# A change to a kernel

A Trainium2 kernel in raw Bass. Each change is traced through the code before it is run; then its result is given, and at the end why.

## The inputs

From the reference program:

~~~python
D_MODEL = 1024
BATCH = 1
SEQ = 512
DEPTH = 1
MEM_LEN = 256
HEAD_DIM = 64
ATTN_WIDTH = D_MODEL // 2
N_Q_HEADS = ATTN_WIDTH // HEAD_DIM
N_KV_HEADS = N_Q_HEADS // 4
Q_PER_KV = N_Q_HEADS // N_KV_HEADS
WINDOW = 128
BLOCK = 128
CONV_CH = D_MODEL // 4
CONV_WIDTH = 31
MEM_WIDTH = D_MODEL // 4
N_MEM_HEADS = MEM_WIDTH // HEAD_DIM
MIX_WIDTH = ATTN_WIDTH + CONV_CH + MEM_WIDTH
ROPE_THETA = 500000.0
ROPE_DIM = HEAD_DIM // 4
D_FF = 256 * math.ceil(8 * D_MODEL / 3 / 256)
EPS = 1e-6
Q_COLS = N_Q_HEADS * HEAD_DIM
KV_COLS = N_KV_HEADS * HEAD_DIM
GLU_COLS = 2 * CONV_CH
MQ_COLS = N_MEM_HEADS * HEAD_DIM
IN_COLS = Q_COLS + 2 * KV_COLS + GLU_COLS + MQ_COLS
SPLITS = [Q_COLS, Q_COLS + KV_COLS, Q_COLS + 2 * KV_COLS, Q_COLS + 2 * KV_COLS + GLU_COLS]
DEPTH_2 = 2
N_MIXERS = 2
N_HEADS = 16
N_KV_HEADS_2 = 4
GROUP = N_HEADS // N_KV_HEADS_2
IDX_HEADS = 8
IDX_DIM = 64
TOPK_MAX = 256
Q_BLOCK = 128
ROPE_THETA_2 = 10000.0
CONV_WIDTH_2 = 3
NORM_EPS = 1e-6
def setup_inputs(seed=0):
    out = dict(first_inputs(seed))
    for name, value in second_inputs(seed + 1).items():
        if name != "x":
            out[name + "_2"] = value
    return out
def setup_inputs(seed=0):
    import zlib
    import numpy as np
    out = dict(_drawn_inputs(seed))
    spreads = {}
    factors = {'g_q': 7.972,
     'g_k': 7.877,
     'sinks': 64.0,
     'b_dw': 3.859,
     'g_conv_ln': 2.918,
     'b_conv_ln': 8.0,
     'g_mem': 8.0,
     'g_mq': 8.0,
     'g_mk': 8.0,
     'norm1_g_2': 4.602,
     'norm2_g_2': 7.299,
     'attn_q_norm_g_2': 8.0,
     'attn_k_norm_g_2': 8.0,
     'idx_k_ln_g_2': 8.0,
     'idx_k_ln_b_2': 8.0}
    for name, (base, spread) in spreads.items():
        noise = np.random.default_rng([zlib.crc32(name.encode()), seed]).standard_normal(out[name].shape)
        drawn = base * np.exp(spread * noise) if base else spread * noise
        out[name] = __import__('jax').numpy.asarray(drawn.astype(out[name].dtype))
    for name, factor in factors.items():
        out[name] = (out[name] * factor).astype(out[name].dtype)
    return out
~~~

## The kernel

This version passes the check below. Parts that the changes do not touch are left out, as marked.

~~~python
from contextlib import ExitStack
import math
import numpy as np
import concourse.bass as bass
from concourse import mybir
ALU = mybir.AluOpType
ACT = mybir.ActivationFunctionType
F32 = mybir.dt.float32
F32R = mybir.dt.float32r
BF16 = mybir.dt.bfloat16
I32 = mybir.dt.int32
AX_X = mybir.AxisListType.X
P = 128
T = 512
D = 1024
KC = D // P
FF = 2816
FC = FF // P
M = 256
TT = T // P
MT = M // P
# ... lines 22 to 32 left out
CONV_A = 31
# ... lines 34 to 65 left out
    def at(self, key):
        assert self.keys[self.given] == key, (key, self.keys[self.given])
        self.given += 1
        return self.sem
def build(nc, A, out):
    ctx = ExitStack()
    with ctx:
# ... lines 73 to 91 left out
        (matsA, _, qnA, ropA, memx, mh_hi, mh_lo, qA, kA, vA, mq, mk, mv, _, glu, conv, sig, pA, pTA, hsA, hrA,
         ident16A, mask16A, qscA, qnsA, osbA) = stage_memory([
            ("matsA", NMATS, F32), ("roomA", 2 * P, F32), ("qnA", 2 * T, F32), ("ropA", 2 * T, F32), ("memx", KC * M, F32), ("mh_hi", KC * M, F32R), ("mh_lo", KC * M, F32R),
            ("qA", 4 * T, F32), ("kA", T, F32), ("vA", TT * 2 * HV, F32), ("mq", 2 * T, F32), ("mk", 2 * M, F32),
            ("mv", 2 * MT * 2 * HV, F32), ("roomA2", 2 * T, F32), ("glu", 2 * (PAD_A + T), F32),
            ("conv", 2 * T, F32), ("sig", T, F32), ("pA", 4 * M, F32),
            ("pTA", 4 * M, F32), ("hsA", 2 * T, F32), ("hrA", T, F32),
            ("ident16A", P, BF16), ("mask16A", 2 * P, BF16), ("qscA", 64, F32), ("qnsA", 64, F32), ("osbA", 4 * P, F32)])
        _, outA_lo, outA_hi = stage_memory([("under_outA", 4 * P, F32), ("outA_lo", KC * T, F32R), ("outA_hi", KC * T, F32R)])
        (matsB, _, qB, kB, vB, qi, ki, _, dmask, score, relu, pB, pTB, qnB, hsB, hrB, ropB, kraw,
         ident16B, mask16B, qscB, qnsB, osbB) = \
            stage_memory([
                ("matsB", NMATS, F32), ("roomB", 2 * P, F32), ("qB", 8 * T, F32), ("kB", 2 * T, F32), ("vB", TT * 4 * HV, F32),
                ("qi", 4 * T, F32), ("ki", T, F32), ("roomB2", 2 * T, F32), ("dmask", 9 * P, BF16),
                ("score", 9 * P, F32), ("relu", 2 * T, F32), ("pB", 4 * T, F32),
                ("pTB", 4 * T, F32), ("qnB", 2 * T, F32), ("hsB", 2 * T, F32), ("hrB", T, F32), ("ropB", 2 * T, F32),
# ... lines 108 to 134 left out
        def chunk(t, k, width=T):
            return t[:, k * width:(k + 1) * width]
# ... lines 137 to 144 left out
        PAIRS_A = [("win", j, b) for j in range(4) for b in range(TT)] + [("mem", j, b) for j in range(2) for b in range(TT)]
        PAIRS_B = [("dsa", j, b) for b in range(TT) for j in range(8)]
        TILES_A = ["g0", "a0", "kA", "g1", "a1", "vA", "qA0", "qA1", "qA2", "qA3", "mq0", "mq1",
                   "mk0", "mk1", "mv0", "mv1"]
        TILES_B = ["ki", "wi", "qi0", "qi1", "qi2", "qi3", "vB0", "vB1", "kB0", "kB1"] + [f"qB{t}" for t in range(8)]
        first_job, at = {}, 0
        for stage, count in (("ffn0", UP_JOBS + DOWN_JOBS), ("mixA", len(TILES_A)), ("outA", KC),
                             ("ffn1", UP_JOBS + DOWN_JOBS), ("mixB", len(TILES_B)), ("outB", KC),
# ... lines 153 to 187 left out
        h_lo_done = sem("h_lo_done")
# ... lines 189 to 217 left out
        def has_norm(t):
            return t[:2] in ("kA", "qA", "mq", "mk", "kB", "qB", "ki")
        def has_rope(t):
            return t[:2] in ("kA", "qA", "kB", "qB", "ki", "qi")
        def is_token_major(t):
            return t[:2] in ("vA", "mv", "vB", "wi")
        def is_query(t):
            return t[:2] in ("qA", "mq", "qB")
        HEADS = [t for t in TILES_A + TILES_B if has_norm(t) or has_rope(t)]
        NORMS = [t for t in HEADS if has_norm(t) and not is_query(t)]
        SQUARES = [t for t in HEADS if has_norm(t)]
        SCALED = [t for t in HEADS if is_query(t) or t[:2] == "qi"]
        def step_of_rope(t):
            if t == "ki":
                return 6
            at = (TILES_A if t in TILES_A else TILES_B).index(t)
# ... lines 234 to 237 left out
        ROPES = [t for tiles in (TILES_A, TILES_B) for m in range(len(tiles) + 4) for t in ropes_at(tiles, m)]
# ... lines 239 to 241 left out
        h_scaled = Marks(sem("h_scaled"), SCALED)
# ... lines 243 to 249 left out
        h_sin = Marks(sem("h_sin"), ROPES)
# ... lines 251 to 254 left out
        def before_in_ring(t):
            mine, n = ring_of(t)
            return mine[n - 2] if n >= 2 else None
        def straight(t):
            if t in RINGED:
# ... lines 260 to 265 stand in the diff
        def rot_sem(t):
            if t in RINGED:
                n = ring_of(t)[1]
                return rot_ring[n % 2 + (0 if t in TILES_A else 2)], 64 * (n // 2 + 1)
            return rot_key[t], 64
        def norm_columns(t, which):
            n = [u for u in NORMS if (u in TILES_A) == (t in TILES_A)].index(t)
            hr, count = (hrA if t in TILES_A else hrB), (2 * MT if t[:2] == "mk" else 2 * TT)
            return hr[:, which * 64 + n * 8:which * 64 + n * 8 + count]
        evac = Marks(sem("evac"), [t for t in TILES_A + TILES_B if is_token_major(t) or t == "ki" or t[0] == "g"])
        TURNED = [t for t in TILES_A + TILES_B if is_token_major(t)]
        v_turned = Marks(sem("v_turned"), TURNED)
        v_done = Marks(sem("v_done"), TURNED)
        def tile_bank(t):
            if t in TILES_B:
                return bank(TILES_B.index(t) % 4)
            m = TILES_A.index(t)
            return bank({0: 0, 1: 1, 2: 3, 3: 5}.get(m, (m + 1) % 2))
        def turn_bank(t):
            return bank(6) if t in TILES_A else tile_bank(t)
        def features_of(t):
            if t == "vA":
                return sig[:, :]
            if t[:2] == "mv":
                return sig[:, int(t[2]) * M:(int(t[2]) + 1) * M]
            return relu[0:8, 0:T] if t == "wi" else chunk(pB, int(t[2]))
        glu_done = Marks(sem("glu_done"), ["a0", "a1"])
        QUERIES = [t for t in TILES_A if is_query(t)], [t for t in TILES_B if is_query(t)]
        PAIRS = PAIRS_A + PAIRS_B
        HALVES = [pair + (half,) for pair in PAIRS for half in range(2)]
        GROUPS = [("a", n) for n in range(len(PAIRS_A) // 2)] + [("b", n) for n in range(len(PAIRS_B) // 2)]
        def keys_of(pair):
            return {"win": P if pair[2] == 0 else 2 * P, "mem": M, "dsa": (pair[2] + 1) * P}[pair[0]]
# ... lines 299 to 326 left out
        u_pt_act = Marks(sem("u_pt_act"), [p for p in PAIRS if not kept_by_dve(p)])
# ... lines 328 to 332 left out
        o_out = Marks(sem("o_out"), GROUPS)
# ... lines 334 to 336 left out
        G_ORDER = GROUPS[:len(PAIRS_A) // 2] + ["c0", "c1"] + GROUPS[len(PAIRS_A) // 2:]
        g_hi = Marks(sem("g_hi"), G_ORDER)
        g_lo = Marks(sem("g_lo"), G_ORDER)
        IDX = [(b, h) for b in range(1, TT) for h in range(8)]
        i_score = Marks(sem("i_score"), IDX)
        i_relu = Marks(sem("i_relu"), IDX)
        i_sum = Marks(sem("i_sum"), IDX)
        TOPS = []
        for b in range(1, TT):
# ... lines 346 to 354 stand in the diff
        def index_step(m):
            return index_slot(m, 0) + index_slot(m, 1)
        starts = {1: 0, 2: 2 * P, 3: 5 * P}
        TAB = ["ang", "turns", "whole", "r1p", "r1", "r2p", "r2", "r3p", "r3", "clamp"]
        d_conv = Marks(sem("d_conv"), [(t, c) for c in range(2) for t in range(CONV_A)])
        d_misc = Marks(sem("d_misc"),
                       ["g0_scaled", "a0_scaled", "onesA", "ident16A", "mask16A", "mem_rstd"] +
# ... lines 362 to 364 left out
        a_misc = Marks(sem("a_misc"),
                       ["sink8", ("tabA", "sin"), ("tabA", "abs"), ("tabA", "cos"), "mem_std", "mem_hi", "stdA",
                        "conv_sq0", "conv_sq1", "conv_std", "conv_y0", "conv_y1",
                        ("tabB", "sin"), ("tabB", "abs"), ("tabB", "cos"), "stdB"])
# ... lines 369 to 382 left out
        def after(eng, marks, key):
            eng.wait_ge(marks.sem, marks.value[key])
# ... lines 385 to 389 left out
        def _(sp):
            def load(first, i, step, src):
                slot, width = first % RING, src.shape[-1]
                sp.wait_ge(w_lo_done, i * step + (first + 1))
                sp.dma_start(w_raw[:, slot * WT:slot * WT + width], src).then_inc(w_in[slot], 16)
            def tile_of(w, n):
                return A[w][bass.ds(n, 1), :, :].rearrange("a p n -> (a p) n")
            def up_tile(n, i, s):
                load(first_job[f"ffn{n}"] + s, i, 4, tile_of(f"{('gate', 'up')[s % 2]}{n}", i * 2 + s // 2))
            def ffn(n):
# ... lines 400 to 403 left out
                with sp.Fori(1, FC // 2) as i:
                    for s in range(4):
                        up_tile(n, i, s)
                with sp.Fori(0, KC) as j:
                    for s in range(4):
                        load(J + UP_JOBS + s, j, 4,
                             A[f"down{n}"][bass.ds(j, 1), :, DOWN_CUTS[s] * P:DOWN_CUTS[s + 1] * P]
                             .rearrange("a p n -> (a p) n"))
            def project(stage, count):
                J = first_job[stage]
                with sp.Fori(0, count // 4) as i:
                    for s in range(4):
                        load(J + s, i, 4, tile_of(WEIGHTS[stage], i * 4 + s))
            sp.dma_start(cols[:, :], A["cols"]).then_inc(consts_in, 16)
            for k in range(KC):
                if k < 2:
                    up_tile(0, 0, k)
                sp.dma_start(chunk(x, k), A["x"][k]).then_inc(x_in[k], 16)
# ... lines 422 to 424 left out
            sp.dma_start(identity[:, :], A["mats"][:, 0:P]).then_inc(identity_in, 16)
            def swap_halves(t):
                if t in TILES_A:
                    sp.wait_ge(swaps_cleared, 1)
                if t in RINGED:
# ... lines 430 to 435 stand in the diff
                        after(sp, h_sin, "ki")
                half = 8 if t in TILES_A else HD // 2
                for head in range(0, P, HD):
                    for to, of in ((head, head + half), (head + half, head)):
                        sp.dma_start(turned(t)[to:to + half, :], straight(t)[of:of + half, :]).then_inc(rot_sem(t)[0], 16)
            def mixer(tiles, mix, last, weights):
                J = first_job[mix]
                for j in range(len(tiles) + KC):
                    if j < len(tiles):
                        width = KC * 8 if tiles[j] == "wi" else WT
                        if tiles is TILES_B and j in (4, 5):
                            after(sp, shift_acc, (3, j - 4, KC - 1))
                        load(J + j, 0, 4, A[weights][j, :, 0:width])
                    else:
                        load(J + j, 0, 4, A[WEIGHTS[last]][j - len(tiles)])
# ... lines 451 to 456 left out
            mixer(TILES_B, "mixB", "outB", "w_mix_b")
# ... lines 458 to 461 left out
            for j in range(KC):
                sp.wait_ge(x_done, 8 * 7 + j + 1)
                sp.dma_start(out[j], chunk(x, j)).then_inc(out_done, 16)
            sp.wait_ge(out_done, 16 * KC)
        @block.gpsimd
        def _(pool):
            def ada_load(n, piece):
                pool.wait_ge(ada_sum_done, n * 8 + (2 * piece + 2))
                src = A["ada_w"][bass.ds(n, 1), :, piece * 2 * ADA:(piece + 1) * 2 * ADA]
# ... lines 471 to 486 left out
            def tables(which, positions, freq, turn):
                pool.wait_ge(ada_sum_done, 8 * ADA_PER_FFN * turn + 4)
                if turn == 2:
                    after(pool, h_roped, "qA3")
                pool.dma_start(tab_one.bitcast(I32), A[positions]).then_inc(pos_in, 16)
                pool.wait_ge(pos_in, 16 * turn)
                def did(step):
                    return g_misc.at((which, step))
                def stands(step):
                    after(pool, g_misc, (which, step))
# ... lines 497 to 503 left out
                for part, step, before in ((PI_A, "r1", "whole"), (PI_B, "r2", "r1"), (PI_C, "r3", "r2")):
                    stands(before)
                    pool.tensor_scalar(tab_sin, tab_two, part, None, ALU.mult).then_inc(did(step + "p"), 1)
                    stands(step + "p")
                    pool.tensor_tensor(tab_one, tab_one, tab_sin, ALU.subtract).then_inc(did(step), 1)
# ... lines 509 to 516 left out
            pool.memset(pA[:, T:2 * T], 0.0).then_inc(swaps_cleared, 1)
            pool.dma_start(memx[:, :], A["mem"]).then_inc(stage_in, 16)
            pool.dma_start(matsA[:, :], A["mats"]).then_inc(stage_in, 16)
            def halve_memory(part, done, before):
                after(pool, g_misc, before)
                pool.tensor_tensor(qA[:, 0:part * M], qA[:, 0:part * M], qA[:, part * M:2 * part * M], ALU.add)\
# ... lines 523 to 534 stand in the diff
                    after(pool, a_misc, "mem_hi")
                    for k in range(4):
                        low = pool.tensor_tensor(chunk(mh_lo, k), chunk(memx, k), f32(chunk(mh_hi, k)), ALU.subtract)
                    low.then_inc(mem_low, 1)
            after(pool, h_roped, "qA3")
# ... lines 540 to 544 left out
            pool.dma_start(matsB[:, :], A["mats"]).then_inc(stage_in, 16)
            for j in range(LEAD, len(TILES_B) + KC):
                split(first_job["mixB"] + j)
            after(pool, h_roped, "qB7")
            ada_steps(2)
        @block.tensor
        def _(pe):
            def product(ready, dest, pairs, first, last):
                for n, ((s_hi, s_lo), (m_hi, m_lo)) in enumerate(pairs):
# ... lines 554 to 557 left out
                    mm = pe.matmul(dest, s_lo, m_hi, start=False, stop=last and n == len(pairs) - 1)
# ... lines 559 to 562 left out
            def take(first, i=0, step=4):
                pe.wait_ge(w_lo_done, i * step + (first + 1 + RING))
# ... lines 565 to 585 left out
            def first_two(js, n, pairs=1):
# ... lines 587 to 594 left out
                for pair in range(pairs):
                    last = pair == pairs - 1
                    take(js + 2 * pair + 1)
                    for k in range(KC):
# ... lines 599 to 607 left out
                        if (pair, k) == TOTAL_AT.get(n):
                            norm_total(n)
                        if (pair, k) == SPREAD_AT.get(n):
                            norm_spread(n)
            def ffn(n):
                J = first_job[f"ffn{n}"]
                N = 2 * n
                def up(i, modulation, first=False, normed_first=None):
                    if first:
                        first_two(J, N, RAW_PAIRS.get(N, 1))
                    if normed_first == 0:
                        pe.wait_ge(hid_done, i * 2 + (n * FC + 1))
                        take(J + 1, i)
                        for k in range(KC):
                            pe.wait_ge(h_lo_done, N * KC + k + 1)
# ... lines 623 to 626 left out
                    for s in range(2 * RAW_PAIRS.get(N, 1) if first else 2 if normed_first == 0 else 0, 4):
# ... lines 628 to 630 left out
                        ready = (lambda k: pe.wait_ge(h_lo_done, N * KC + k + 1)) if s == normed_first else None
# ... lines 632 to 641 left out
                def down(i):
                    for s in range(8):
                        tile, part = s // 4, s % 4
                        js = J + UP_JOBS + s
                        pe.wait_ge(hid_lo_done, n * FC + DOWN_CUTS[part + 1] + 2)
                        if part == 0:
                            pe.wait_ge(x_done, i * 2 + (8 * (2 * n + 1) + tile - 1))
                        take(js, i, 8)
                        c0, c1 = DOWN_CUTS[part], DOWN_CUTS[part + 1]
                        product(None, bank(4 + tile),
                                [(weights(js, c - c0), (chunk(hid_hi, c), chunk(hid_lo, c))) for c in range(c0, c1)],
                                part == 0, part == 3).then_inc(job_done, 1)
# ... lines 654 to 688 left out
            def freed(tiles, m):
                if m < 4:
                    return
                t = tiles[m - 4] if tiles is TILES_B else tiles[{4: 1, 5: 0}.get(m, m - 2)]
                if is_token_major(t):
                    after(pe, v_done if tiles is TILES_B else evac, t)
# ... lines 695 to 698 left out
                elif is_query(t) or t[:2] == "qi":
                    after(pe, h_scaled, t)
                else:
                    after(pe, h_gained, t)
            def tile_job(tiles, stage, m, n_norm, between):
# ... lines 704 to 706 left out
                ready = (lambda k: pe.wait_ge(h_lo_done, n_norm * KC + k + 1)) if m == 2 else None
# ... lines 708 to 711 left out
                for k in range(KC):
                    if ready:
                        ready(k)
                    if mem:
                        mm = product(None, dest[:, 0:M], [(weights(js, k), (chunk(mh_hi, k, M), chunk(mh_lo, k, M)))],
# ... lines 717 to 725 left out
            def turn_tile(tiles, m):
# ... lines 727 to 731 left out
                rows, blocks = (8 if t == "wi" else P), (MT if t[:2] == "mv" else TT)
# ... lines 733 to 736 left out
            def head_sum(t, mats):
                after(pe, h_sq, t)
                n = h_sq.value[t] - 1
                hs = hsA if mats is matsA else hsB
                if is_query(t):
                    if t == "qB0":
                        after(pe, h_std, "kB1")
                    if t == "qA0":
                        after(pe, a_misc, "mem_std")
# ... lines 746 to 756 left out
                for b in range(MT if t[:2] == "mk" else TT):
# ... lines 758 to 761 left out
            def head_spread(t):
# ... lines 763 to 768 left out
                    after(pe, h_normed, h_normed.keys[h_normed.value[t] - 2])
                rstd = norm_columns(t, 1)
                for b in range(MT if t[:2] == "mk" else TT):
                    for half in range(2):
                        mm = pe.matmul(bank(5)[half * HD:(half + 1) * HD, b * P:(b + 1) * P],
# ... lines 774 to 782 stand in the diff
                        score(pairs[u])
                    if 2 <= u < len(pairs) + 2:
                        turn(pairs[u - 2])
                    if 3 <= u < len(pairs) + 3:
                        values(pairs[u - 3])
                    if u >= 5 and u % 2 == 1:
                        group_turn(group_of(pairs[u - 4]))
                    sums(u)
# ... lines 791 to 808 left out
            def pair_turn(pair, p, width, mats):
                X, n = PAIRS.index(pair), keys_of(pair)
                if X >= 1:
                    kept_before(PAIRS[X - 1])
                for half, to in enumerate(turned_places(pair)):
                    after(pe, u_exp, pair + (half,))
                    at = (2 * (X % 2) + half) * width
                    for c in range(n // P):
                        mm = pe.transpose(to[:, c * P:(c + 1) * P], p[:, at + c * P:at + (c + 1) * P], mats[:, 0:P])
                mm.then_inc(u_turned.at(pair), 1)
# ... lines 819 to 839 left out
            def group_turn(group):
                G = GROUPS.index(group)
                osb, mats = (osbA, matsA) if group[0] == "a" else (osbB, matsB)
# ... lines 843 to 854 left out
            pe.wait_ge(stage_in, 32)
            def betweenA(m, part):
                if part == 0 and m >= 2 and TILES_A[m - 2] in h_normed.value:
                    head_spread(TILES_A[m - 2])
                if part == 0 and is_token_major(TILES_A[m - 1]):
# ... lines 860 to 866 stand in the diff
                                       start=True, stop=True)
                    mm.then_inc(p_misc.at("mem_total"), 1)
                if part == 1 and m == 7:
                    after(pe, d_misc, "mem_rstd")
                    after(pe, h_normed, "kA")
                    for q in range(MT):
                        mm = pe.matmul(bank(5)[:, q * P:(q + 1) * P], hrA[:, 64 + 40 + q:64 + 41 + q].to_broadcast([P, P]),
# ... lines 874 to 878 left out
            def sumsA(u):
# ... lines 880 to 884 left out
                if u == 5:
                    after(pe, a_misc, "conv_sq1")
# ... lines 887 to 891 left out
                if u == len(PAIRS_A) + 2:
                    out_chunk("outA", 0, oA_hi, oA_lo, ("a", 1), True)
                    after(pe, d_misc, "conv_rstd")
                    for b in range(TT):
                        mm = pe.matmul(bank(5)[:, b * P:(b + 1) * P],
                                       hrA[:, 64 + 32 + b:64 + 32 + b + 1].to_broadcast([P, P]), identity[:, :],
# ... lines 898 to 901 left out
            def scoreA(pair):
                kind, j, b = pair
                if PAIRS_A.index(pair) == 1:
# ... lines 905 to 907 left out
                if b == 0 and kind == "mem":
                    after(pe, h_normed, f"mk{j}")
                    after(pe, h_scaled, f"mq{j}")
                    after(pe, v_done, f"mv{j}")
                if kind == "win":
                    n, lo = (P, 0) if b == 0 else (2 * P, (b - 1) * P)
                    pair_score(pair, lambda rows: qA[rows, j * T + b * P:j * T + (b + 1) * P],
                               lambda rows: kA[rows, lo:lo + n], ident16A[:, :], mask16A[:, 2 * P - n:2 * P])
                else:
                    pair_score(pair, lambda rows: mq[rows, j * T + b * P:j * T + (b + 1) * P],
                               lambda rows: mk[rows, j * M:(j + 1) * M], None, None)
            def valuesA(pair):
                kind, j, b = pair
                if kind == "win":
                    pair_values(pair, pTA, M, lambda half: [vA[:, (2 * q + half) * HV:(2 * q + half + 1) * HV]
                                                            for q in ([b] if b == 0 else [b - 1, b])])
                else:
# ... lines 925 to 932 stand in the diff
            out_chunk("outA", 5, oA_hi, oA_lo, "c1", last=True)
            out_rest("outA", 2, oA_hi, oA_lo)
            ffn(1)
            first_two(first_job["mixB"], 3)
            pe.wait_ge(stage_in, 48)
            def index_pair(pair):
                I = IDX.index(pair[0])
# ... lines 940 to 949 left out
            def betweenB(m, part):
                if part == 0 and m == 5:
                    head_spread("ki")
                if part == 0 and TILES_B[m - 2] in h_normed.value and m > 4:
                    head_spread(TILES_B[m - 2])
                if part == 0 and m == 3:
                    after(pe, evac, "ki")
                    pe.matmul(bank(6), matsB[:, P:2 * P], kraw[:, :], start=True, stop=True)\
                        .then_inc(p_misc.at("ki_total"), 1)
                if part == 1 and m == 3:
                    turn_tile(TILES_B, 1)
                if part == 0 and is_token_major(TILES_B[m - 1]) and m > 2:
                    turn_tile(TILES_B, m - 1)
                if part == 0 and has_norm(TILES_B[m - 1]):
                    head_sum(TILES_B[m - 1], matsB)
                if part == 0 and m == 4:
                    head_sum("ki", matsB)
                if index_slot(m, part):
                    index_pair(index_slot(m, part))
            for m in range(2, len(TILES_B)):
                tile_job(TILES_B, "mixB", m, 3, betweenB)
            betweenB(len(TILES_B), 0)
            def scoreB(pair):
                _, j, b = pair
                n = (b + 1) * P
                if b == 0:
                    after(pe, h_roped, f"qB{j}")
# ... lines 977 to 979 left out
                pair_score(pair, lambda rows: qB[rows, j * T + b * P:j * T + (b + 1) * P],
                           lambda rows: kB[rows, (j // 4) * T:(j // 4) * T + n], ident16B[:, :],
                           dmask[:, at:at + n] if b else mask16B[:, P:2 * P])
            def valuesB(pair):
                _, j, b = pair
                pair_values(pair, pTB, T, lambda half: [vB[:, ((j // 4) * 2 * TT + 2 * q + half) * HV:
                                                           ((j // 4) * 2 * TT + 2 * q + half + 1) * HV]
                                                        for q in range(b + 1)])
            def sumsB(u):
                if u == len(PAIRS_B) + 2:
# ... lines 990 to 998 stand in the diff
            ffn(2)
            J = first_job["mixC"]
            role_done = (c_done, z_done, y_done)
            first_two(J, 5)
            for i in range(2):
                for q in range(0 if i else 2, 12):
                    ready = (lambda k: pe.wait_ge(h_lo_done, 5 * KC + k + 1)) if (i, q) == (0, 2) else None
# ... lines 1006 to 1012 left out
        def _(act):
            def split(first, i, step):
                slot = first % RING
                act.wait_ge(w_in[slot], i * (16 * step // RING) + 16 * (first // RING + 1))
                act.wait_ge(job_done, i * step + (first + 1))
                act.activation(chunk(w_hi, slot, WT), chunk(w_raw, slot, WT), ACT.Copy).then_inc(w_hi_done, 1)
            def lead(first, i=0, step=4):
                if first + LEAD < JOBS or step > 4:
                    split(first + LEAD, i, step)
# ... lines 1022 to 1048 left out
            def tables(which, sign):
                after(act, g_misc, (which, "clamp"))
                act.activation(tab_sin, tab_one, ACT.Sin, scale=sign).then_inc(a_misc.at((which, "sin")), 1)
                act.activation(tab_two, tab_one, ACT.Abs).then_inc(a_misc.at((which, "abs")), 1)
                after(act, a_misc, (which, "abs"))
                act.activation(tab_cos, tab_two, ACT.Sin, bias=tiny[:, 1:2], scale=-1.0)\
                    .then_inc(a_misc.at((which, "cos")), 1)
            def ffn(n, shift, next_gain=None):
                norm(2 * n, shift)
                J = first_job[f"ffn{n}"]
                def up(i, first=False):
                    for s in range(4):
# ... lines 1061 to 1069 left out
                        elif first and s % 2 == 0 and u < RAW_PAIRS.get(2 * n, 0):
# ... lines 1071 to 1114 left out
            def head_square(t, hs, src=None):
                n = h_sq.value[t] - 1
                W = M if t[:2] == "mk" else T
# ... lines 1118 to 1120 left out
            def head_scale(t, gain, dest):
                if t in RINGED and before_in_ring(t):
                    after(act, h_sin, before_in_ring(t))
                act.activation(dest, tile_bank(t), ACT.Copy, scale=gain).then_inc(h_scaled.at(t), 1)
            def head_gain(t, gain, dest):
                if t == "kB0":
                    after(act, v_turned, "vB1")
                W = M if t[:2] == "mk" else T
                act.activation(dest, tile_bank(t)[:, 0:W], ACT.Copy, scale=gain).then_inc(h_gained.at(t), 1)
            def keep_tile(t, m, dest, scale=1.0):
                after(act, v_turned, t)
                of = turn_bank(t)[:, 0:{"mv": M, "wi": TT * 8}.get(t[:2], T)]
# ... lines 1133 to 1137 left out
            def query_std(which, count):
                after(act, sq_read, QUERIES[which == "B"][-1])
                act.activation(qstd[:, 0:count], bank(4 if which == "B" else 7)[:, 0:count], ACT.Sqrt, bias=tiny[:, 0:1],
                               scale=1.0 / HD).then_inc(a_misc.at("std" + which), 1)
            def head_std(t):
                after(act, sq_read, t)
                std = norm_columns(t, 0)
                at = 64 + 8 * (h_std.value[t] - 1)
                act.activation(std, bank(4)[:, at:at + std.shape[-1]], ACT.Sqrt, bias=tiny[:, 0:1], scale=1.0 / HD)\
# ... lines 1147 to 1169 left out
            def attention(pairs, p, width, pT, qsc, others):
                for u in range(len(pairs) + 5):
                    if 2 <= u < len(pairs) + 2 and not kept_by_dve(pairs[u - 2]):
                        keep_turned(pairs[u - 2], pT, width)
                    if u < len(pairs):
                        exp_pair(pairs[u], p, width, qsc)
                        if u % 2 and pairs[u][0] == "win":
                            sink_exp(group_of(pairs[u]))
                    if u >= 5 and u % 2 == 1:
                        group_high(group_of(pairs[u - 4]))
                    others(u)
            act.wait_ge(consts_in, 16)
            act.activation(c_act[:, :], col("c", 0, KC), ACT.Silu).then_inc(prep, 1)
            act.activation(sink8[:, :], col("sinks", 0, 8), ACT.Copy).then_inc(a_misc.at("sink8"), 1)
# ... lines 1184 to 1203 left out
            for m in range(2, len(TILES_A) + 1):
# ... lines 1205 to 1212 left out
                elif t[:2] == "mk":
                    head_gain(t, col("g_mk"), chunk(mk, int(t[2]), M))
                elif t in ("vA", "mv0", "mv1"):
# ... lines 1216 to 1219 left out
                    act.activation(features_of(t), tile_bank(t)[:, 0:T if t == "vA" else M], ACT.Copy)\
# ... lines 1221 to 1230 left out
                if t[:2] == "mv":
                    keep_tile(t, m - 1, values_place(mv, int(t[2]) * 2 * MT, 2 * MT))
                if m == 6:
                    after(act, p_misc, "mem_total")
                    act.activation(hrA[:, 40:40 + MT], bank(7)[:, 64:64 + MT], ACT.Sqrt, bias=tiny[:, 0:1], scale=1.0 / D)\
                        .then_inc(a_misc.at("mem_std"), 1)
                if m == 9:
                    after(act, d_misc, ("mem", KC - 1))
                    act.activation(mh_hi[:, :], memx[:, :], ACT.Copy).then_inc(a_misc.at("mem_hi"), 1)
                if m == 13:
                    query_std("A", 8 * len(QUERIES[0]))
            def conv_part(u):
                if u == 4:
                    for c in range(2):
                        after(act, d_misc, f"ctr{c}")
                        act.activation(chunk(hsA, c), chunk(conv, c), ACT.Square).then_inc(a_misc.at(f"conv_sq{c}"), 1)
                if u == 25:
                    after(act, p_misc, "conv_var")
                    act.activation(hrA[:, 32:32 + TT], bank(5)[:, 0:TT], ACT.Sqrt, bias=tiny[:, 0:1], scale=1.0 / (2 * P))\
                        .then_inc(a_misc.at("conv_std"), 1)
                if u == 26:
                    for c in range(2):
                        after(act, d_misc, f"conv_n{c}")
                        act.activation(chunk(conv, c), chunk(conv, c), ACT.Silu, bias=col("cln_b", c))\
                            .then_inc(a_misc.at(f"conv_y{c}"), 1)
                if u == 27:
                    for c in range(2):
                        after(act, a_misc, f"conv_y{c}")
                        act.activation(oA_hi[4 + c], chunk(conv, c), ACT.Copy).then_inc(g_hi.at(f"c{c}"), 1)
            exp_table()
            attention(PAIRS_A, pA, M, pTA, qscA, conv_part)
# ... lines 1262 to 1269 left out
            for m in range(2, len(TILES_B) + 1):
                t = TILES_B[m - 1]
# ... lines 1272 to 1274 left out
                if t[:2] in ("qB", "qi"):
                    head_scale(t, col("g_q2") if t[:2] == "qB" else 1.0, straight(t))
# ... lines 1277 to 1284 left out
                if m < len(TILES_B):
# ... lines 1286 to 1297 left out
                for b, h in index_step(m):
                    n = (b + 1) * P
                    I = IDX.index((b, h))
                    after(act, i_score, (b, h))
                    after_nth(act, i_sum, I - 2)
                    act.activation(relu[:, (I % 2) * T:(I % 2) * T + n], bank(6 + I % 2)[:, 0:n], ACT.Relu)\
# ... lines 1304 to 1329 left out
        def _(dve):
            def split(first, i=0, step=4):
                slot = first % RING
                dve.wait_ge(w_hi_done, i * step + (first + 1))
# ... lines 1334 to 1342 left out
            def clear_sum(r):
                if r:
                    dve.wait_ge(h_lo_done, KC * r)
                dve.memset(ssum[:, :], 0.0).then_inc(ss_done, 1)
            def update_x(r, j, b, gates, job, i, step):
                dve.wait_ge(job_done, i * step + (job + 1 + RING))
# ... lines 1349 to 1368 left out
            def norm(n, gain, shift):
# ... lines 1370 to 1372 left out
                dve.reciprocal(token_rstd[:, :], token_std[:, :]).then_inc(rstd_done, 1)
# ... lines 1374 to 1385 left out
                for k in range(KC + 1):
                    if k < KC:
                        if k >= ring:
                            dve.wait_ge(h_lo_done, KC * n + k - ring + 1)
# ... lines 1390 to 1395 left out
                    if k:
                        dve.wait_ge(h_hi_done, KC * n + k)
                        dve.scalar_tensor_tensor(chunk(h_lo, k - 1), chunk(tmp, (k - 1) % ring), shift[:, k - 1:k],
                                                 f32(chunk(h_hi, k - 1)), ALU.add, ALU.subtract)\
                            .then_inc(h_lo_done, 1)
# ... lines 1401 to 1414 left out
            def ffn(n, gain, shift, gates, next_gain=None):
# ... lines 1416 to 1433 left out
                def up(i, modulation, first=False):
                    for s in range(4):
# ... lines 1436 to 1444 left out
                        raw = first and u < RAW_PAIRS.get(2 * n, 0)
# ... lines 1446 to 1448 left out
                        elif raw and s % 2 == 0:
                            dve.wait_ge(h_lo_done, KC * (2 * n + 1))
# ... lines 1451 to 1526 left out
            def narrow(which, mats, ident, mask):
                at = MATS["mask"][0]
                dve.tensor_copy(ident[:, :], mats[:, 0:P]).then_inc(d_misc.at("ident16" + which), 1)
                dve.tensor_copy(mask[:, :], mats[:, at:at + 2 * P]).then_inc(d_misc.at("mask16" + which), 1)
            def head_rstd(t):
                after(dve, h_std, t)
                dve.reciprocal(norm_columns(t, 1), norm_columns(t, 0)).then_inc(h_rstd.at(t), 1)
            def head_norm(t, dest):
                W = M if t[:2] == "mk" else T
# ... lines 1536 to 1544 left out
            def head_rope(t, rop, dest):
                before = ROPES.index(t) - 1
                after(dve, h_scaled if t in RINGED else h_normed, t)
                after_nth(dve, h_roped, before)
                dve.tensor_tensor(chunk(rop, 0), straight(t), tab_cos, ALU.mult)
                dve.wait_ge(*rot_sem(t))
                dve.tensor_tensor(chunk(rop, 1), turned(t), tab_sin, ALU.mult).then_inc(h_sin.at(t), 1)
                after(dve, h_sin, t)
                dve.tensor_tensor(dest, chunk(rop, 0), chunk(rop, 1), ALU.add).then_inc(h_roped.at(t), 1)
            def query_inverse(which, count, qsc, qns):
                after(dve, a_misc, "std" + which)
                dve.reciprocal(qinv[:, 0:count], qstd[:, 0:count]).then_inc(d_misc.at("qinv" + which), 1)
# ... lines 1557 to 1585 left out
            def group_norm(group, osb):
# ... lines 1587 to 1590 left out
                if first_pair(group)[0] == "win":
# ... lines 1592 to 1595 left out
                    dve.reciprocal(inverse, total).then_inc(o_inv.at(group), 1)
                else:
                    dve.reciprocal(inverse, out_[:, :, HD:HV].rearrange("p u d -> p (u d)")).then_inc(o_inv.at(group), 1)
# ... lines 1599 to 1608 left out
            def attention(pairs, qns, pT, width, osb, others):
                for u in range(len(pairs) + 5):
                    if u < len(pairs):
                        pair_max(pairs[u], qns)
                    if 2 <= u < len(pairs) + 2 and kept_by_dve(pairs[u - 2]):
                        keep_turned(pairs[u - 2], pT, width)
                    if u >= 4 and u % 2 == 0 and u - 4 < len(pairs):
                        group_norm(group_of(pairs[u - 4]), osb)
                    if u >= 6 and u % 2 == 0:
                        group_low(group_of(pairs[u - 6]))
                    others(u)
# ... lines 1620 to 1652 left out
            taps = [(t, c) for c in range(2) for t in range(CONV_A)]
            def conv_tap(t, c):
                src = glu[:, c * (PAD_A + T) + t:c * (PAD_A + T) + t + T]
                w = col("w_dw", c * CONV_A + t)
                if t == 0:
                    after(dve, glu_done, f"a{c}")
                    dve.tensor_scalar(bank(2 + c), src, w, col("b_dw", c), ALU.mult, ALU.add).then_inc(d_conv.at((t, c)), 1)
                else:
                    after(dve, d_conv, (t - 1, c))
                    dve.scalar_tensor_tensor(chunk(conv, c) if t == CONV_A - 1 else bank(2 + c), src, w, bank(2 + c),
                                             ALU.mult, ALU.add).then_inc(d_conv.at((t, c)), 1)
            done = 0
            for m in range(2, len(TILES_A) + 1):
                t = TILES_A[m - 1]
                if t == "a0":
                    a0 = glu[:, PAD_A:PAD_A + T]
                    dve.wait_ge(job_done, J + m + RING)
                    dve.tensor_tensor(a0, bank(1), ssum[:, :], ALU.mult).then_inc(d_misc.at("a0_scaled"), 1)
                    after(dve, evac, "g0")
                    after(dve, d_misc, "a0_scaled")
# ... lines 1673 to 1679 stand in the diff
                    dve.tensor_tensor(glu[:, PAD_A + T + PAD_A:2 * (PAD_A + T)], sig[:, :], tile_bank(t),
# ... lines 1681 to 1701 stand in the diff
                if m == 14:
                    query_inverse("A", 8 * len(QUERIES[0]), qscA, qnsA)
            def conv_part(u):
                if u == 3:
                    after(dve, p_misc, "conv_total")
# ... lines 1707 to 1709 left out
                if u == 26:
                    after(dve, a_misc, "conv_std")
                    dve.reciprocal(hrA[:, 64 + 32:64 + 32 + TT], hrA[:, 32:32 + TT]).then_inc(d_misc.at("conv_rstd"), 1)
# ... lines 1713 to 1721 left out
            after(dve, a_misc, "sink8")
            attention(PAIRS_A, qnsA, pTA, M, osbA, conv_part)
# ... lines 1724 to 1730 left out
            dve.tensor_tensor(relu[0:8, 0:T], bank(1)[0:8, :], ssum[0:8, :], ALU.mult).then_inc(d_misc.at("wi_scaled"), 1)
            def index_sum(b, h):
                n = (b + 1) * P
                I = IDX.index((b, h))
                s = score[:, starts[b]:starts[b] + n]
                r = relu[:, (I % 2) * T:(I % 2) * T + n]
                w = wi[:, b * 8 + h:b * 8 + h + 1]
                after(dve, i_relu, (b, h))
                if h == 0:
                    dve.tensor_scalar(s, r, w, None, ALU.mult).then_inc(i_sum.at((b, h)), 1)
                else:
                    after(dve, i_sum, (b, h - 1))
                    dve.scalar_tensor_tensor(s, r, w, s, ALU.mult, ALU.add).then_inc(i_sum.at((b, h)), 1)
            def take_top(b, r):
                n = (b + 1) * P
                s = score[:, starts[b]:starts[b] + n]
                if r == 0:
                    after(dve, i_sum, (b, 7))
                    at = MATS["mask"][0] + P
                    dve.tensor_tensor(s[:, n - P:n], s[:, n - P:n], matsB[:, at:at + P], ALU.add)\
# ... lines 1751 to 1754 left out
                dve.match_replace(s, top8[:, :], s, TAKEN).then_inc(top.at((b, r, "take")), 1)
                if r == ROUNDS - 1:
                    after(dve, top, (b, r, "take"))
                    dve.tensor_scalar(dmask[:, starts[b]:starts[b] + n], s, TAKEN / 2, MASKED, ALU.is_gt, ALU.mult)\
                        .then_inc(top.at((b, "mask")), 1)
# ... lines 1760 to 1766 stand in the diff
                        .then_inc(d_misc.at("ki_ctr"), 1)
                n = "ki" if m == 4 else TILES_B[m - 2]
                if n in h_rstd.value and m > 4:
                    head_rstd(n)
                if m == 4:
                    after(dve, a_misc, ("tabB", "cos"))
                for r in ropes_at(TILES_B, m):
                    head_rope(r, ropB, ki[:, :] if r == "ki" else
                              chunk({"kB": kB, "qB": qB, "qi": qi}[r[:2]], int(r[2])))
                if m == 4:
                    head_rstd("ki")
                for b, r in ROUND_LIST[done:done + TOPS_AT.get(m, 0)]:
                    take_top(b, r)
                done += TOPS_AT.get(m, 0)
                for b, h in index_step(m):
                    index_sum(b, h)
# ... lines 1783 to 1790 stand in the diff
            ffn(2, geff[:, KC:2 * KC], modc[:, 3 * KC:4 * KC], modc[:, 5 * KC:6 * KC], geff[:, 2 * KC:3 * KC])
            norm(5, geff[:, 2 * KC:3 * KC], modc[:, 6 * KC:7 * KC])
            for l in range(2):
                dve.memset(zc[:, l * (PAD_B + T):l * (PAD_B + T) + PAD_B], 0.0)
# ... lines 1795 to 1863 left out
def layout(v):
# ... lines 1865 to 1885 left out
    a["mem"] = np.ascontiguousarray(g["mem"][0].T.reshape(KC, P, M).transpose(1, 0, 2)).reshape(P, KC * M)
# ... lines 1887 to 1927 left out
~~~

## The check

Each version is built for the chip and then run in the instruction-level simulator with its race detector on. The run must end, and the outputs must be finite and agree with the reference within bounds. A version can fail by a data race, a semaphore race, a deadlock, NaN or inf, wrong values, a read of memory that it has not written, or a refusal by the build. The simulator fills memory that was never written with NaN and refuses most reads of bytes that still belong to an earlier tile.

## Change 1, to the kernel above

~~~diff
--- before.py
+++ after.py
@@ -260,6 +260,8 @@
                 return chunk(qnA if t in TILES_A else qnB, ring_of(t)[1] % 2)
             return {"kA": pA[:, 0:T], "ki": kraw[:, :], "kB0": chunk(pB, 2), "kB1": chunk(pB, 3)}[t]
         def turned(t):
+            if t == "qB7":
+                return relu[:, 0:T]
             if t in RINGED:
                 return chunk(pTA if t in TILES_A else pTB, ring_of(t)[1] % 2)
             return {"kA": pA[:, T:2 * T], "ki": chunk(pTB, 2), "kB0": chunk(pTB, 2), "kB1": chunk(pTB, 3)}[t]
@@ -346,9 +348,9 @@
             TOPS += [(b, "tri")] + [(b, r, s) for r in range(ROUNDS) for s in ("max", "take")] + [(b, "mask")]
         top = Marks(sem("top"), TOPS)
         ROUND_LIST = [(b, r) for b in range(1, TT) for r in range(ROUNDS)]
-        TOPS_AT = {9: 4, 10: 4, 11: 3, 12: 3, 13: 4, 14: 3, 15: 3, 16: 3, 17: 3}
+        TOPS_AT = {9: 3, 10: 3, 11: 2, 12: 3, 13: 3, 14: 3, 15: 3, 16: 3, 17: 2}
         TOP_EARLY = sum(TOPS_AT.values())
-        TAPS_AT = {2: 5, 3: 6, 4: 6, 5: 6, 6: 6, 7: 6, 8: 2, 9: 4, 10: 4, 11: 4, 12: 4, 13: 4, 14: 3, 15: 2}
+        TAPS_AT = {2: 3, 3: 3, 4: 6, 5: 6, 6: 5, 7: 6, 8: 3, 9: 5, 10: 5, 11: 5, 12: 4, 13: 4, 14: 4, 15: 3}
         def index_slot(m, part):
             at = 4 * (m - 6) + 2 * part - 2
             return IDX[max(at, 0):at + 2] if 0 <= at < len(IDX) else []
@@ -430,6 +432,8 @@
                     after(sp, h_scaled, t)
                     if before_in_ring(t):
                         after(sp, h_sin, before_in_ring(t))
+                    if t == "qB7":
+                        after(sp, i_sum, IDX[-1])
                 else:
                     after(sp, h_normed, t)
                     if t == "kB0":
@@ -523,12 +527,11 @@
                     .then_inc(g_misc.at(done), 1)
             for j in range(LEAD, len(TILES_A) + KC):
                 split(first_job["mixA"] + j)
-                if j == 4:
+                if j == 5:
                     pool.wait_ge(stage_in, 32)
-                    pool.wait_ge(h_lo_done, 2 * KC)
                     pool.tensor_tensor(qA[:, :], memx[:, :], memx[:, :], ALU.mult).then_inc(g_misc.at("mem_sq"), 1)
                     halve_memory(4, "mem_sum4", "mem_sq")
-                if j == 5:
+                if j == 6:
                     halve_memory(2, "mem_sum2", "mem_sum4")
                     halve_memory(1, "mem_sum", "mem_sum2")
                 if j == 11:
@@ -774,9 +777,10 @@
                                        rstd[:, 2 * b + half:2 * b + half + 1].to_broadcast([P, HD]), identity[:, :],
                                        start=True, stop=True)
                 mm.then_inc(h_spread.at(t), 1)
-            def attention(pairs, score, turn, values, sums):
+            def attention(pairs, score, turn, values, sums, std):
                 for u in range(len(pairs) + 5):
                     if u == 2:
+                        after(pe, a_misc, std)
                         after(pe, u_score, pairs[1])
                         idle(10)
                     if u < len(pairs):
@@ -860,7 +864,7 @@
                     turn_tile(TILES_A, m - 1)
                 if part == 0 and has_norm(TILES_A[m - 1]):
                     head_sum(TILES_A[m - 1], matsA)
-                if part == 1 and m == 5:
+                if part == 0 and m == 6:
                     after(pe, g_misc, "mem_sum")
                     for q in range(MT):
                         mm = pe.matmul(bank(7)[:, 64 + q:65 + q], qA[:, q * P:(q + 1) * P], ones[:, 0:1],
@@ -925,8 +929,7 @@
                     pair_values(pair, pTA, M, lambda half: [mv[:, (2 * (j * MT + q) + half) * HV:
                                                                (2 * (j * MT + q) + half + 1) * HV] for q in range(MT)])
             take(first_job["outA"] + 1)
-            after(pe, a_misc, "stdA")
-            attention(PAIRS_A, scoreA, lambda pair: pair_turn(pair, pA, M, matsA), valuesA, sumsA)
+            attention(PAIRS_A, scoreA, lambda pair: pair_turn(pair, pA, M, matsA), valuesA, sumsA, "stdA")
             out_chunk("outA", 6, oA_hi, oA_lo, ("a", 9))
             out_chunk("outA", 7, oA_hi, oA_lo, ("a", 11))
             out_chunk("outA", 4, oA_hi, oA_lo, "c0")
@@ -990,9 +993,9 @@
                     for k in range(6):
                         out_chunk("outB", k, oB_hi, oB_lo, ("b", 12 + k // 2), k == 0)
             take(first_job["outB"] + 1)
-            after(pe, a_misc, "stdB")
+            after(pe, h_scaled, "qB7")
             after(pe, i_relu, IDX[-1])
-            attention(PAIRS_B, scoreB, lambda pair: pair_turn(pair, pB, T, matsB), valuesB, sumsB)
+            attention(PAIRS_B, scoreB, lambda pair: pair_turn(pair, pB, T, matsB), valuesB, sumsB, "stdB")
             out_chunk("outB", 6, oB_hi, oB_lo, ("b", 15))
             out_chunk("outB", 7, oB_hi, oB_lo, ("b", 15), last=True)
             out_rest("outB", 4, oB_hi, oB_lo)
@@ -1673,7 +1676,6 @@
                     dve.tensor_tensor(a0, sig[:, :], a0, ALU.mult).then_inc(glu_done.at(t), 1)
                     ones_beside(vA, 2 * TT)
                     ones_beside(mv, 4 * MT).then_inc(d_misc.at("onesA"), 1)
-                    narrow("A", matsA, ident16A, mask16A)
                 if t == "a1":
                     after(dve, evac, "g1")
                     dve.wait_ge(job_done, J + m + RING)
@@ -1681,21 +1683,23 @@
                                       ALU.mult).then_inc(glu_done.at(t), 1)
                 if TILES_A[m - 2] in h_rstd.value:
                     head_rstd(TILES_A[m - 2])
+                if m == 6:
+                    narrow("A", matsA, ident16A, mask16A)
+                if m == 7:
+                    after(dve, a_misc, "mem_std")
+                    dve.reciprocal(hrA[:, 64 + 40:64 + 40 + MT], hrA[:, 40:40 + MT]).then_inc(d_misc.at("mem_rstd"), 1)
+                for step, c in taps[done:done + TAPS_AT.get(m, 0)]:
+                    conv_tap(step, c)
+                done += TAPS_AT.get(m, 0)
                 if ropes_at(TILES_A, m) == ["kA"]:
                     after(dve, a_misc, ("tabA", "cos"))
                 for r in ropes_at(TILES_A, m):
                     head_rope(r, ropA, kA[:, :] if r == "kA" else chunk(qA, int(r[2])))
-                if m == 7:
-                    after(dve, a_misc, "mem_std")
-                    dve.reciprocal(hrA[:, 64 + 40:64 + 40 + MT], hrA[:, 40:40 + MT]).then_inc(d_misc.at("mem_rstd"), 1)
                 if m == 8:
                     after(dve, p_misc, "mem_spread")
                     for k in range(KC):
                         dve.scalar_tensor_tensor(chunk(memx, k, M), chunk(memx, k, M), col("g_mem", k), bank(5)[:, 0:M],
                                                  ALU.mult, ALU.mult).then_inc(d_misc.at(("mem", k)), 1)
-                for step, c in taps[done:done + TAPS_AT.get(m, 0)]:
-                    conv_tap(step, c)
-                done += TAPS_AT.get(m, 0)
                 n = TILES_A[m - 2]
                 if n in h_normed.value:
                     head_norm(n, straight(n) if n == "kA" else chunk(mk, int(n[2]), M))
@@ -1760,7 +1764,7 @@
             ones_beside(vB, 4 * TT).then_inc(d_misc.at("onesB"), 1)
             narrow("B", matsB, ident16B, mask16B)
             done = 0
-            for m in range(2, len(TILES_B) + 2):
+            for m in range(2, len(TILES_B) + 1):
                 if m == 2:
                     after(dve, p_misc, "ki_total")
                     dve.scalar_tensor_tensor(kraw[:, :], bank(6), -1.0 / HD, kraw[:, :], ALU.mult, ALU.add)\
@@ -1783,8 +1787,10 @@
                 if n in h_normed.value and m > 3:
                     head_norm(n, straight(n))
             def topB(u):
-                for b, r in ROUND_LIST[TOP_EARLY + u - 6:TOP_EARLY + u - 5] if u >= 6 else []:
+                for b, r in ROUND_LIST[TOP_EARLY + u - 1:TOP_EARLY + u] if u >= 1 else []:
                     take_top(b, r)
+                if u == 3:
+                    head_rope("qB7", ropB, chunk(qB, 7))
             query_inverse("B", 8 * len(QUERIES[1]), qscB, qnsB)
             attention(PAIRS_B, qnsB, pTB, T, osbB, topB)
             project("outB", 4, modc[:, 2 * KC:3 * KC], geff[:, KC:2 * KC])
~~~

### Trace

1. The hunks, in the diff's order.
 - `turned("qB7")` becomes `relu[:, 0:T]` instead of a `pTB` chunk.
 - `TOPS_AT` and `TAPS_AT` get new counts (semaphores `top`, `d_conv`).
 - SP `swap_halves` adds a wait on `i_sum` for `IDX[-1]` before qB7's four DMAs.
 - Pool: the squares of `memx` into `qA` move from j=4 to j=5, the later halvings from j=5 to j=6, and `wait_ge(h_lo_done, 2 * KC)` goes.
 - PE `attention` takes `std` and waits for it at u=2, not before the call.
 - PE `mem_total` (bank 7, columns 64 and 65) moves from m=5 part 1 to m=6 part 0.
 - PE before attention B: `stdB` is replaced by `h_scaled` of qB7.
 - DVE in A: `narrow` moves to m=6, `mem_rstd` and the taps ahead of the ropes.
 - DVE in B: the loop ends at m=18, `topB` starts at u=1, and qB7's rope comes at u=3.

2. Tap counts. New: 3+3+6+6+5+6+3+5+5+5+4+4+4+3 = 62. The list has 2×31 = 62, so every `d_conv` key is still given, in list order. Cumulative counts are 3, 6, 12, 18, 23, 29 (m=7), 32 (m=8). The first tap of channel 1 is index 31, run at m=8 where it formerly ran at m=7. It waits `glu_done` of a1, incremented by DVE at m=5. Bank 3 is therefore entered by the taps later than before, and after kA's tile has left it. The last tap is still at m=15.

3. Top rounds. Old `TOP_EARLY` is 4+4+3+3+4+3+3+3+3 = 30, new is 3+3+2+3+3+3+3+3+2 = 25. Old index at u is 30+u-6 = 24+u for u≥6; new is 25+u-1 = 24+u for u≥1. At u=1 index 25 and at u=5 index 29 are taken, and from u=6 both versions take the same round. No round is skipped or doubled, and any later mask is ready at the same u. The early slots only move later. `take_top` still waits `i_sum`, whose last key is given in the m loop: `index_slot(12, 0)` gives `IDX[22:24]`.

4. Could qB7's rope be given twice or out of order? `Marks.at` asserts order. qB7 has index 17 and the old loop ran one pass past 18. The body of `ropes_at` is left out; the old bound to m=19 fits a step of 19 for qB7, which would be what that pass served. The other work at m=19 is empty: `TILES_B[17]` has no `h_rstd` or `h_normed` entry, `index_slot(19, ·)` starts beyond 24, and `TOPS_AT` has no 19. The single new call at u=3 replaces it.

5. Is qB7's rope fed and finished? SP writes `relu` after `i_sum` of the last index pair. That wait follows all DVE reads of both relu halves and hence ACT's writes of them. The wi features in `relu[0:8]` were used before, because the index sums multiply by `wi`. The DMAs increment the same `rot_sem` by 4×16 = 64; the previous user of that ring semaphore is behind `h_sin` of qB5. DVE waits for the full count before reading `turned(t)`.

6. What may attention overwrite before u=3? ACT puts turned probabilities into `pTB` from u=2; the new place avoids that. `straight(qB7)` is in `qnB` and the products are in `ropB`, separate names from `pB` and `pTB`. If the output buffers overlay them, which the omitted allocation does not show, DVE's first `group_norm` is at u=4, after the u=3 rope, and ACT's first `group_high` at u=5 depends on that group. `turned(qB6)` was in `pTB`, but its rope precedes DVE's `pair_max(0)`, which precedes exp, turn and keep.

7. Does anybody need qB7 before DVE can rope it? Pair 7 has j=7, b=0, and `scoreB` waits `h_roped` of qB7 at u=7. DVE at u=3 needs only score 3. Pool's `after(pool, h_roped, "qB7")` before `ada_steps(2)` simply passes later, and still protects the tables. No cycle arises.

8. Does the delayed `stdB` open a PSUM race? qB6 and qB7 use `bank(16 % 4)` = 0 and `bank(17 % 4)` = 1. `h_scaled` is exactly what `freed` takes as the release of a query bank, and it is awaited for qB7. The square sums read by `query_std` are in bank 4, and `a_misc` stdB is awaited at u=2 before the first turn. `i_relu` of the last pair guards banks 6 and 7. The score banks are in left-out lines; the printed waits cover tile banks 0–3.

9. The same question for A. `query_std("A")` reads bank 7 at ACT m=13. PE's `freed` at m=15 waits for mk1 (`m - 2` = 13) through `h_gained`, which ACT gives at m=14. ACT is strict FIFO according to the Trainium skill's PSUM page, so that instruction is behind `stdA`. PE is already ordered after the bank 7 read before any score.

10. Memory sum. Pool finishes `mem_sum` after `split` of job 6 and before `split` of job 7. PE needs it in tile 6, which needs only split 6. ACT's `mem_std` at m=6 comes after vA's evacuation and `keep_tile`; PE at part 0 turns vA first, then makes `mem_total`. DVE at m=7 waits `mem_std`, PE at m=7 part 1 waits `mem_rstd`. The chain runs forward. Bank 7 gets query sums only after `head_sum("qA0")` waits `mem_std`. The query ropes into `qA` follow DVE's m=7 wait, so PE has read the sums.

11. Was the removed `h_lo_done` wait protecting `qA`? The loops fit RING = 4, so job 5's split needs job 1 done, which a raw first pair can reach before the norm's last `h_lo`. Through job 1 alone the wait is thus not implied. Norm 1 works on `tmp`, `h_hi`, `h_lo`; the placement of `tmp` is left out, and no printed line puts it in `qA`. The source is covered by `stage_in` 32, and the earlier Pool memset of `pA` and DMA into `memx` use the same stage memory before this point. No conflict appears in the printed lines.

12. `narrow` at m=6. `d_misc` order is onesA, ident16A, mask16A, mem_rstd; the calls at m=2, 6, 7 keep it. `matsA` was already loaded for the m=2 call. Taps wait only for `glu_done` and DVE's own sums, so moving them ahead of ropes cannot block.

13. Weighing. The riskiest new access is qB7's swapped halves in `relu`, closed by `after(sp, i_sum, IDX[-1])` and the u=3 rope ahead of the u=4 group work. The remaining doubt is the dropped `h_lo_done` wait, a possible race only if unseen scratch overlaps `qA`. The forecast is a pass.

Verdict before the run: it passes the check (chance of passing: 80 in 100).

### Result

The version passed the check.

## Why change 1 passed

A near version failed with a data race:

~~~text
RaceCondition: Single-core race (core 0)
WRITE(pTB) without proper synchronization with prior op WRITE(pTB) that updates rot_ring3 to 336, but this WRITE only waited on rot_ring3 >= 320. The prior op is SDMA packets on HWDGE queue of SP (qSPDynamicHW) engines 0,1,2,3,4,5,6,7,8,9,10,11,12,13,14,15 (#287 on engine 0).
Prior Instruction I-448 :  SP DMACopy wait:S[h_sin]>=18 out=[dt.float32@pTB_set+512:[[2048, 32], [1, 512]]] in=[dt.float32@qnB_set+33280:[[1024, 32], [1, 512]]] queue=qSPDynamicHW mode=Copy oob_is_err=True cce_op=AluOpType.bypass single_packet=False ant_dge_precooked=False  update:S[rot_ring3]+=16
[cut]
~~~

From that version to this one:

~~~diff
--- before.py
+++ after.py
@@ -261,4 +261,6 @@
             return {"kA": pA[:, 0:T], "ki": kraw[:, :], "kB0": chunk(pB, 2), "kB1": chunk(pB, 3)}[t]
         def turned(t):
+            if t == "qB7":
+                return relu[:, 0:T]
             if t in RINGED:
                 return chunk(pTA if t in TILES_A else pTB, ring_of(t)[1] % 2)
@@ -431,4 +433,6 @@
                     if before_in_ring(t):
                         after(sp, h_sin, before_in_ring(t))
+                    if t == "qB7":
+                        after(sp, i_sum, IDX[-1])
                 else:
                     after(sp, h_normed, t)
~~~

The tight place is qB7's swapped halves. The change moves its rope to `if u == 3:` in `topB`, inside attention, where `keep_turned` already writes `pTB` from u=2. `if t == "qB7": return relu[:, 0:T]` takes the halves out of `pTB`, and `after(sp, i_sum, IDX[-1])` lets SP write `relu` only after the last index sum has read it.

The near version lacks both. Its qB7 is number 11 in the ring of B (qi0 to qi3, then qB0 to qB7), so it uses `chunk(pTB, 1)`, the message's `pTB_set+512`, and `rot_ring3` with target 64 × 6 = 384. The prior DMA raises that semaphore to 336 = 320 + 16, so it is qB7's first DMA; its `S[h_sin]>=18` is qB5's rope. The later writer had seen only 320, qB5's full count. Its instruction is cut from the message; it is likely the first `keep_turned` write reaching chunk 1.

The deciding rule comes from the message: a write must be ordered after the earlier DMA write of those bytes, here by a wait for 384, the full count of qB7's four DMAs, the writer's own or another engine's that it follows. The Trainium skill's DMA page agrees that only the full increment means landed data. Formerly DVE consumed qB7's halves before its attention began, which likely held back the first probabilities. Moving the DMA target removes that need. The near version on a chip: not run.

The trace in hindsight. The forecast was right. Steps 5 and 6 decided it: the `i_sum` wait guards `relu`, and "the new place avoids that" names the `pTB` conflict that the near version met. The recounts hold: 62 taps, 30 and 25 early rounds, index 24+u in both, banks 0 and 1, target semaphore step 64. Step 11 rests on "RING = 4", a value not printed, and on the unseen placement of `tmp`; steps 4, 6 and 8 lean on left-out rope steps, output overlay and score banks; step 10's `keep_tile` for vA is also unprinted. The pass settles, for the simulator only, the doubt about the dropped `h_lo_done` wait and those overlays; the passing version shows no fault there.

To carry over. When a consumer of DMA-written scratch is moved later into a loop, check which writes in that loop reuse the scratch before the consumer's wait. If the scratch moves to another buffer, check that the DMA issuer waits for that buffer's last reader.
